# Startup weight placement and ordering of the squared-sum chain, plus new due points for post-processing the second window group's projections

A Trainium2 kernel in Tile, reviewed for correctness before it was run.

## The reference

~~~python
import math
import jax, jax.numpy as jnp
from jax import lax
import numpy as np
D_MODEL = 1024
BATCH = 1
SEQ = 1024
DEPTH = 1
HEAD_DIM = 64
A_HEADS = 8
A_KV_HEADS = 2
A_GROUP = A_HEADS // A_KV_HEADS
B_HEADS = 8
A_Q_W = A_HEADS * HEAD_DIM
A_KV_W = A_KV_HEADS * HEAD_DIM
B_W = B_HEADS * HEAD_DIM
MIX_W = A_Q_W + B_W
D_IN = A_Q_W + 2 * A_KV_W + 3 * B_W
WINDOW = 128
BLK = 128
ROPE_THETA = 500000.0
ROT_DIM = HEAD_DIM // 4
GRID_W = 64
NA_KH = 8
NA_KW = 16
D_FF = 2816
CONV_W = 3
EPS = 1e-6
kernel_name = "hybrid_window_gqa_neighbourhood_convffn"
def rmsnorm(x, g):
    xf = x.astype(jnp.float32)
    y = xf * lax.rsqrt(jnp.mean(xf * xf, axis=-1, keepdims=True) + EPS)
    return (y * g.astype(jnp.float32)).astype(x.dtype)
def partial_rope(t, cos, sin):
    half = ROT_DIM // 2
    x1 = t[..., :half]
    x2 = t[..., half:ROT_DIM]
    return jnp.concatenate([x1 * cos - x2 * sin, x2 * cos + x1 * sin, t[..., ROT_DIM:]], axis=-1)
def window_gqa_sink(q, k, v, sink):
    B, S = q.shape[0], q.shape[1]
    nb = S // BLK
    span = BLK + 2 * WINDOW
    scale = 1.0 / math.sqrt(HEAD_DIM)
    qb = q.reshape(B, nb, BLK, A_KV_HEADS, A_GROUP, HEAD_DIM)
    qb = jnp.moveaxis(qb, 1, 0)
    pad = ((0, 0), (WINDOW, WINDOW), (0, 0), (0, 0))
    kp = jnp.pad(k, pad)
    vp = jnp.pad(v, pad)
    sink_gr = sink.astype(jnp.float32).reshape(A_KV_HEADS, A_GROUP)[None, :, :, None]
    def block(args):
        q_i, i = args
        start = i * BLK
        k_i = lax.dynamic_slice_in_dim(kp, start, span, axis=1)
        v_i = lax.dynamic_slice_in_dim(vp, start, span, axis=1)
        s = jnp.einsum('bqgrd,bkgd->bgrqk', q_i, k_i).astype(jnp.float32) * scale
        qpos = i * BLK + jnp.arange(BLK)
        kpos = i * BLK - WINDOW + jnp.arange(span)
        valid = (jnp.abs(qpos[:, None] - kpos[None, :]) <= WINDOW) & (kpos[None, :] >= 0) & (kpos[None, :] < S)
        s = jnp.where(valid[None, None, None], s, -1e30)
        m = jnp.maximum(jnp.max(s, axis=-1), sink_gr)
        p = jnp.exp(s - m[..., None])
        denom = jnp.sum(p, axis=-1) + jnp.exp(sink_gr - m)
        o = jnp.einsum('bgrqk,bkgd->bgrqd', p.astype(v_i.dtype), v_i)
        o = o / denom[..., None].astype(o.dtype)
        return jnp.transpose(o, (0, 3, 1, 2, 4))
    out = lax.map(block, (qb, jnp.arange(nb, dtype=jnp.int32)))
    out = jnp.moveaxis(out, 0, 1)
    return out.reshape(B, S, A_Q_W)
def neighbourhood_attention(q, k, v, rpb):
    B, S = q.shape[0], q.shape[1]
    rows = S // GRID_W
    kh = min(NA_KH, rows)
    scale = 1.0 / math.sqrt(HEAD_DIM)
    cs = np.clip(np.arange(GRID_W) - NA_KW // 2, 0, GRID_W - NA_KW)
    col_idx = cs[:, None] + np.arange(NA_KW)[None, :]
    col_off = col_idx - np.arange(GRID_W)[:, None] + (NA_KW - 1)
    qg = jnp.moveaxis(q.reshape(B, rows, GRID_W, B_HEADS, HEAD_DIM), 1, 0)
    kg = k.reshape(B, rows, GRID_W, B_HEADS, HEAD_DIM)
    vg = v.reshape(B, rows, GRID_W, B_HEADS, HEAD_DIM)
    rpb32 = rpb.astype(jnp.float32)
    def row(args):
        q_r, r = args
        rs = jnp.clip(r - kh // 2, 0, rows - kh)
        k_rows = lax.dynamic_slice_in_dim(kg, rs, kh, axis=1)
        v_rows = lax.dynamic_slice_in_dim(vg, rs, kh, axis=1)
        k_win = k_rows[:, :, col_idx]
        v_win = v_rows[:, :, col_idx]
        row_off = rs + jnp.arange(kh) - r + (NA_KH - 1)
        bias = rpb32[:, row_off][:, :, col_off]
        bias = jnp.transpose(bias, (0, 2, 1, 3))
        s = jnp.einsum('bchd,bicjhd->bhcij', q_r, k_win).astype(jnp.float32) * scale + bias[None]
        p = jax.nn.softmax(s.reshape(B, B_HEADS, GRID_W, kh * NA_KW), axis=-1)
        p = p.reshape(B, B_HEADS, GRID_W, kh, NA_KW).astype(v_win.dtype)
        return jnp.einsum('bhcij,bicjhd->bchd', p, v_win)
    out = lax.map(row, (qg, jnp.arange(rows, dtype=jnp.int32)))
    out = jnp.moveaxis(out, 0, 1)
    return out.reshape(B, S, B_W)
def conv_gated_mlp(h, w_gate, w_up, conv_w, conv_b, w_down):
    g = jnp.einsum('bsd,df->bsf', h, w_gate)
    u = jnp.einsum('bsd,df->bsf', h, w_up)
    g = lax.conv_general_dilated(
        g, conv_w[:, None, :], window_strides=(1,),
        padding=((CONV_W // 2, CONV_W // 2),),
        dimension_numbers=('NWC', 'WIO', 'NWC'),
        feature_group_count=D_FF) + conv_b
    return jnp.einsum('bsf,fd->bsd', jax.nn.silu(g) * u, w_down)
def setup_inputs(seed: int = 0) -> dict:
    key = jax.random.key(seed)
    ks = jax.random.split(key, 16)
    f32 = jnp.float32
    nrm = lambda k, shape, s: jax.random.normal(k, shape, f32) * s
    return {
        "x": jax.random.normal(ks[0], (BATCH, SEQ, D_MODEL), f32),
        "norm_mix": 1.0 + nrm(ks[1], (DEPTH, D_MODEL), 0.02),
        "w_in": nrm(ks[2], (DEPTH, D_MODEL, D_IN), D_MODEL ** -0.5),
        "sink": nrm(ks[3], (DEPTH, A_HEADS), 0.5),
        "rpb": nrm(ks[4], (DEPTH, B_HEADS, 2 * NA_KH - 1, 2 * NA_KW - 1), 0.1),
        "norm_a": 1.0 + nrm(ks[5], (DEPTH, A_Q_W), 0.02),
        "norm_b": 1.0 + nrm(ks[6], (DEPTH, B_W), 0.02),
        "w_out": nrm(ks[7], (DEPTH, MIX_W, D_MODEL), MIX_W ** -0.5),
        "norm_ffn": 1.0 + nrm(ks[8], (DEPTH, D_MODEL), 0.02),
        "w_gate": nrm(ks[9], (DEPTH, D_MODEL, D_FF), D_MODEL ** -0.5),
        "w_up": nrm(ks[10], (DEPTH, D_MODEL, D_FF), D_MODEL ** -0.5),
        "conv_w": nrm(ks[11], (DEPTH, CONV_W, D_FF), CONV_W ** -0.5),
        "conv_b": nrm(ks[12], (DEPTH, D_FF), 0.02),
        "w_down": nrm(ks[13], (DEPTH, D_FF, D_MODEL), D_FF ** -0.5),
        "norm_final": 1.0 + nrm(ks[14], (D_MODEL,), 0.02),
    }
def reference(x, norm_mix, w_in, sink, rpb, norm_a, norm_b, w_out, norm_ffn,
              w_gate, w_up, conv_w, conv_b, w_down, norm_final):
    B, S = x.shape[0], x.shape[1]
    pos = jnp.arange(S, dtype=jnp.float32)
    inv_freq = ROPE_THETA ** (-jnp.arange(0, ROT_DIM, 2, dtype=jnp.float32) / ROT_DIM)
    ang = pos[:, None] * inv_freq[None, :]
    cos = jnp.cos(ang)[:, None, :].astype(x.dtype)
    sin = jnp.sin(ang)[:, None, :].astype(x.dtype)
    splits = np.cumsum([A_Q_W, A_KV_W, A_KV_W, B_W, B_W]).tolist()
    h = x
    for l in range(DEPTH):
        hn = rmsnorm(h, norm_mix[l])
        proj = jnp.einsum('bsd,de->bse', hn, w_in[l])
        qa, ka, va, qb, kb, vb = jnp.split(proj, splits, axis=-1)
        qa = partial_rope(qa.reshape(B, S, A_HEADS, HEAD_DIM), cos, sin)
        ka = partial_rope(ka.reshape(B, S, A_KV_HEADS, HEAD_DIM), cos, sin)
        va = va.reshape(B, S, A_KV_HEADS, HEAD_DIM)
        o_a = window_gqa_sink(qa, ka, va, sink[l])
        o_b = neighbourhood_attention(
            qb.reshape(B, S, B_HEADS, HEAD_DIM),
            kb.reshape(B, S, B_HEADS, HEAD_DIM),
            vb.reshape(B, S, B_HEADS, HEAD_DIM), rpb[l])
        mix = jnp.concatenate([rmsnorm(o_a, norm_a[l]), rmsnorm(o_b, norm_b[l])], axis=-1)
        h = h + jnp.einsum('bse,ed->bsd', mix, w_out[l])
        hn = rmsnorm(h, norm_ffn[l])
        h = h + conv_gated_mlp(hn, w_gate[l], w_up[l], conv_w[l], conv_b[l], w_down[l])
    return rmsnorm(h, norm_final)
_drawn_inputs = setup_inputs
def setup_inputs(seed=0):
    import zlib
    import numpy as np
    out = dict(_drawn_inputs(seed))
    spreads = {}
    factors = {'sink': 8.0,
     'norm_a': 5.099,
     'norm_b': 5.049,
     'norm_ffn': 5.244,
     'conv_b': 7.326,
     'norm_final': 2.87}
    for name, (base, spread) in spreads.items():
        noise = np.random.default_rng([zlib.crc32(name.encode()), seed]).standard_normal(out[name].shape)
        drawn = base * np.exp(spread * noise) if base else spread * noise
        out[name] = __import__('jax').numpy.asarray(drawn.astype(out[name].dtype))
    for name, factor in factors.items():
        out[name] = (out[name] * factor).astype(out[name].dtype)
    return out
~~~

## The kernel before

This version passed the check below.

Parts that the change does not touch are left out, as marked.

~~~python
from contextlib import ExitStack
import concourse.bass as bass
import concourse.tile as tile
from concourse import mybir
F32 = mybir.dt.float32
F32R = mybir.dt.float32r
F16 = mybir.dt.float16
I32 = mybir.dt.int32
AF = mybir.ActivationFunctionType
ALU = mybir.AluOpType
PSUM = bass.MemoryType.PSUM
D, S, HD = 1024, 1024, 64
KT = D // 128
NB = S // 128
HALF = 512
ROT = 16
DFF = 2816
FT = DFF // 128
GROUP = 4
EPS = 1e-6
MASKED = 1e30
LAG, LATE = 3, 13
FILL0, FILL1 = 22, 12
RATES = [45, 49, 22, 22, 22, 22, 20, 18, 16, 14]
AHEAD = 4
TURNED, PS, HLS, SPARE_A, LOWS = 3, 5, 1, (2, 5), 1
LEAD = 3
BIAS0, YS = 8, 1
T_AT = (0, 4)
PATH_A, PATH_B = "DPTT", ["QQTQQQTQ"] * 8
T_B, T_NEXT = (0, 3), (3,8)
SPARE_B = [(1, 3), (1, 3), (3,), ()]
WARM = 10
REST = 11
ROWS, GW, KH, KW = 16, 64, 8, 16
RPB_W = 2 * KW - 1
RPB_LEN = RPB_W * (2 * ROWS - 1)
RAW_LEN = RPB_W * (ROWS - 1) + 24
C_NMIX, C_NFFN, C_NFIN, C_NA, C_NB, C_CW, C_CB, C_SINK = 0, 8, 16, 24, 28, 32, 98, 120
C_END = 128
V_TOP, P_TOP, TINY = 2.0 ** 14, 2.0 ** 15, 1e-30
X_TOP, W_TOP, FAINT = 2.0 ** 7, 2.0 ** 13, 1e-24
W_ROOT = W_TOP * 2.0 ** 63
K_ID, K_MA, K_MB, K_SCALE, K_END = 0, 128, 512, 896, 897
def hybrid_layer(tc, xT, w_in, w_out, w_gate, w_up, w_down, small, sink, rpb, consts, rope, out):
    nc = tc.nc
    with ExitStack() as ctx:
        pool = lambda name, bufs, **kw: ctx.enter_context(tc.tile_pool(name=name, bufs=bufs, **kw))
# ... lines 49 to 52 left out
        inner = lambda name, bufs: attention_pools.enter_context(tc.tile_pool(name=name, bufs=bufs))
        wpool = inner("weights", 3)
        tpool = inner("temps", 4)
        apool = inner("att", 2)
        spool = inner("stats", 6)
        vpool = inner("values", 4)
        slots = {"xg": 16, "op": 14, "mix": 8, "rstd": 1}
        def big(name, tag, dt=F32):
            return lpool.tile([128, S], dt, name=name, tag=tag, bufs=slots[tag])
        def tmp(name, dt=F32, n=S):
            return tpool.tile([128, n], dt, name=name, tag="t", padded_shape=[128, S + 2])
        def pairs(name, tag):
            t = lpool.tile([128, 2 * S], F16, name=name, tag=tag, bufs=slots[tag])
            return [(t[:, S * i:S * i + HALF], t[:, S * i + HALF:S * i + S]) for i in range(2)]
        def bank(name, tag):
            return psum.tile([128, HALF], F32, name=name, tag=tag)
# ... lines 69 to 71 left out
        par = cpool.tile([128, C_END], F32, name="par")
        nc.scalar.dma_start(par[:, 0:C_SINK], small)
        ones = cpool.tile([128, 128], F32, name="ones")
        nc.gpsimd.memset(ones, 1.0 / D)
        eps = cpool.tile([128, 1], F32, name="eps")
        nc.gpsimd.memset(eps, EPS)
        p_top = cpool.tile([128, 1], F32, name="p_top")
        nc.gpsimd.memset(p_top, P_TOP)
        minus_half = cpool.tile([128, 4], F32, name="minus_half")
        nc.gpsimd.memset(minus_half, -0.5)
        cst = cpool.tile([128, K_END], F32, name="cst")
# ... lines 83 to 89 left out
        head = [[wpool.tile([128, 4, 128], dt, name="w0", tag=tag, bufs=n) for dt, tag, n in ((F32, "raw", 2), (F32R, "whi", 3), (F32R, "wlo", 3))] for _ in range(2)]
        for ks in (slice(0, 1), slice(1, 4)):
            for m, (raw, _, _) in enumerate(head):
                nc.scalar.dma_start(raw[:, ks], w_in[m, :, ks, :])
        xts = [load_x(0, 2), load_x(1, 2)]
        ctx.enter_context(tc.manual_schedule(engines={mybir.EngineType.PE}))
        warm = cpool.tile([128, 1], F32, name="warm")
        nc.scalar.activation(warm, eps, AF.Square)
        warm_ps = psum.tile([128, HALF], F32, name="warm_ps", tag="pt")
        for _ in range(WARM):
            nc.tensor.matmul(warm_ps[:, 0:128], ones, ones, start=True, stop=True)
        mark = {}
        def behind(*names):
            stack = ExitStack()
            for n in names:
                stack.enter_context(tc.issue_after(mark[n].ins))
            return stack
        def fetch_w(src):
            raw = wpool.tile([128, 4, 128], F32, name="raw", tag="raw", bufs=2)
            nc.sync.dma_start(raw, src)
            return raw
        def halve_w(raw):
            hi, lo = (wpool.tile([128, 4, 128], F32R, name=n, tag=n) for n in ("whi", "wlo"))
            mark["weights"] = nc.scalar.activation(hi, raw, AF.Copy)
            mark["weights low"] = (nc.gpsimd if mark.get("attention") else nc.vector).tensor_tensor(lo, raw, f32(hi[:, :, :]), op=ALU.subtract)
            return [(hi[:, j, :], lo[:, j, :]) for j in range(4)]
        def load_w(src):
            return halve_w(fetch_w(src))
        def load_w16(src):
            raw = fetch_w(src)
            hi, lo = (wpool.tile([128, 4, 128], F16, name=n, tag=n, padded_shape=[128, 8, 128]) for n in ("whi", "wlo"))
            nc.scalar.activation(hi, raw, AF.Copy, scale=wo_by)
            nc.vector.scalar_tensor_tensor(lo, raw, wo_by, hi, op0=ALU.mult, op1=ALU.subtract)
            return [(hi[:, j, :], lo[:, j, :]) for j in range(4)]
        def block(ps, w, x, h, first, last):
            nc.tensor.matmul(ps, w[0], x[0][:, tsl(h)], start=first, stop=False)
            nc.tensor.matmul(ps, w[0], x[1][:, tsl(h)], start=False, stop=False)
            nc.tensor.matmul(ps, w[1], x[0][:, tsl(h)], start=False, stop=last)
        def product16(ps, ws, xs, h):
            for i, (w, x) in enumerate(zip(ws, xs, strict=True)):
                for a, b in ((w[0], x[h][0]), (w[0], x[h][1]), (w[1], x[h][0])):
                    nc.tensor.matmul(ps, a, b, start=i == 0 and b is x[h][0] and a is w[0], stop=i == len(ws) - 1 and a is w[1])
                yield
        def product(ps, ws, xs, h):
            for i, (w, x) in enumerate(zip(ws, xs, strict=True)):
                block(ps, w, x, h, i == 0, i == len(ws) - 1)
                yield
        def split_scaled(src, scale, name, tag):
            hi, lo = big(name + "h", tag, F32R), big(name + "l", tag, F32R)
            nc.scalar.activation(hi, src, AF.Copy, scale=scale)
            nc.vector.scalar_tensor_tensor(lo, src, scale, f32(hi[:, :]), op0=ALU.mult, op1=ALU.subtract)
            return hi, lo
        def split16(src, tag):
            t = lpool.tile([128, 2 * S], F16, name="mg", tag=tag, bufs=slots[tag])
            v = t[:, :].rearrange("p (i s w) -> p i s w", i=2, s=2)
            x = src[:, :].rearrange("p (i w) -> p i w", i=2)
            nc.scalar.activation(v[:, :, 0], x, AF.Copy)
            nc.vector.tensor_tensor(v[:, :, 1], x, v[:, :, 0], op=ALU.subtract)
            return [(v[:, i, 0], v[:, i, 1]) for i in range(2)]
        def squares(tiles, halves=1, scales=None):
            acc = None
            n = S // halves
            for k, t in enumerate(tiles):
                s2 = tmp("sq")
                for i in range(halves):
                    cols = slice(i * n, (i + 1) * n)
                    nc.scalar.activation(s2[:, cols], t[:, cols], AF.Square, scale=scales[k] if scales else 1.0)
                    if acc is not None:
                        nc.vector.tensor_tensor(s2[:, cols], s2[:, cols], acc[:, cols], op=ALU.add)
                acc = s2
            return acc
        def inverse_power(sq, dim, tag):
            ps = bank("st", tag)
            for c in range(4):
                nc.tensor.transpose(ps[:, c * 128:(c + 1) * 128], sq[:, c * 128:(c + 1) * 128], ident)
            v = cpool.tile([128, 4], F32, name="v4", tag="v4", bufs=4)
            nc.vector.tensor_reduce(v, ps[:, :].rearrange("p (c w) -> p c w", w=128), axis=mybir.AxisListType.X, op=ALU.add)
            nc.vector.tensor_scalar(v, v, 1.0 / dim, EPS, op0=ALU.mult, op1=ALU.add)
            nc.gpsimd.tensor_tensor(v, v, minus_half, op=ALU.pow)
            return v
        def inverse_narrow(sqs, dim, tag, n=4):
            ps = bank("ss", tag)
            for i, sq in enumerate(sqs):
                for c in range(n):
                    nc.tensor.matmul(ps[:, c:c + 1], sq[:, c * 128:(c + 1) * 128], ones[:, 0:1], start=c == 0 and i == 0,
                                     stop=i == len(sqs) - 1, skip_group_check=True)
            v = cpool.tile([128, 4], F32, name="v4", tag="v4", bufs=4)
            nc.scalar.activation(v[:, 0:n], ps[:, 0:n], AF.Sqrt, bias=eps, scale=float(D) / dim)
            nc.vector.reciprocal(v[:, 0:n], v[:, 0:n])
            return v
# ... lines 180 to 186 left out
        def top(rows, tag, name):
            v, m = (cpool.tile([128, 1], F32, name=name + x, tag=name + x) for x in "vm")
# ... lines 189 to 198 left out
        def evacuate(t, ps, h, grid):
            if not grid:
                mark["copied"] = nc.vector.tensor_tensor(t[:, tsl(h)], ps, rstd1[:, tsl(h)], op=ALU.mult)
            else:
                v = lambda ap: ap.rearrange("p (r b c) -> p r b c", b=NB, c=8)
# ... lines 204 to 206 left out
        def rotate(t, n, order=()):
# ... lines 208 to 216 left out
            nc.vector.tensor_tensor(f[m], f[m], rc[m], op=ALU.mult)
            mark["turned"] = nc.vector.tensor_tensor(f[m], f[m], u[m], op=ALU.add)
            with behind(*order):
                back = [nc.sync.dma_start(rows(s), fold(s)) for s in range(2)]
            mark["back"] = back[1]
            mark.setdefault("first back", back[1])
        def split_pair(t, early=False):
            a, b = big("q", "op", F32R), big("q", "op", F32R)
            nc.scalar.activation(a, t, AF.Copy, scale=-HD ** -0.5)
            lo = t[:, :].bitcast(F32R)
            nc.vector.scalar_tensor_tensor(lo, t, -HD ** -0.5, f32(a[:, :]), op0=ALU.mult, op1=ALU.subtract)
# ... lines 228 to 265 left out
        gains, ups = cpool.tile([128, 8], F32, name="gains"), [None] * 8
# ... lines 267 to 269 left out
        def split_v(t, rows):
            n = rows.stop - rows.start
            top, down = (vpool.tile([128, 1], F32, name=x, tag=x) for x in ("top", "down"))
            up = cpool.tile([128, 1], F32, name="up", tag="up", bufs=6)
# ... lines 274 to 281 left out
            if mark.get("begun"):
                flat = tpool.tile([128, 2 * S], F16, name="vhl", tag="t", padded_shape=[128, 2 * S + 4])
# ... lines 284 to 347 left out
        def staged():
            if not stage:
                t = big("stage", "op").bitcast(F16)
                stage.extend(apool.tile([128, 3, 2, 128], F16, name="hl", tag=f"hl{i}", bufs=1) for i in range(HLS))
# ... lines 352 to 354 left out
        class Rows:
            def __init__(self, spare=False):
                pool, at = (lpool, dict(tag="mix", bufs=slots["mix"], padded_shape=[128, 2 * S])) if spare else (apool, dict(tag="turned", bufs=TURNED))
                self.tile = pool.tile([128, 1536], F16, name="turned", **at)[:, :].rearrange("p (b i s q) -> p b i s q", i=3, s=2, q=128)
            def softmax(self, path, j, ps, n, bias, nsink=None, skip=0):
                c = n // 128
                with tc.high_priority(offset=50):
                    p = apool.tile([128, 386], F32, name="p", tag="p", bufs=PS)
                    nm, sm = (spool.tile([128, 1], F32, name=x) for x in ("nm", "sm"))
                    if nsink is not None:
                        nc.gpsimd.tensor_copy(p[:, n:n + 1], nsink)
                    nc.vector.tensor_tensor_reduce(
                        out=apart(p[:, 0:n]), in0=apart(ps[:, 0:n]), in1=bias, scale=1.0, scalar=3e38 if nsink is None else nsink,
                        op0=ALU.add, op1=ALU.min, accum_out=nm)
                    e = n if nsink is None else n + 1
                    nc.scalar.activation(p[:, 0:e], p[:, 0:e], AF.Exp, bias=nm, scale=-1.0, accum_out=sm)
                    nc.vector.reciprocal(sm, sm)
                    x = apart(p[:, 0:n])
                    if path in "PT":
                        mark["scaled"] = nc.gpsimd.tensor_scalar(x, x, sm, P_TOP, op0=ALU.mult, op1=ALU.mult)
                    if path == "T":
                        return lambda: self.turn(j, p, c, skip)
# ... lines 377 to 381 left out
                    else:
                        by = spool.tile([128, 1], F32, name="by")
                        nc.vector.tensor_scalar(by, sm, P_TOP, None, op0=ALU.mult)
                        nc.scalar.activation(hi, x, AF.Copy, scale=by)
                        if path == "D":
                            nc.vector.scalar_tensor_tensor(lo, x, by, hi, op0=ALU.mult, op1=ALU.subtract)
                        else:
                            y = apart(apool.tile([128, 384], F32, name="y", tag="y", bufs=YS)[:, 0:n])
                            nc.gpsimd.tensor_scalar(y, x, sm, P_TOP, op0=ALU.mult, op1=ALU.mult)
                            nc.gpsimd.tensor_tensor(lo, y, hi, op=ALU.subtract)
                    mark["flip"] = nc.sync.dma_start(self.tile[:, j, skip:skip + c].rearrange("p i s q -> p (i s) q"), hl[:, 0:c], transpose=True)
            def turn(self, j, p, c, skip):
                ps = bank("pt", "pt")
# ... lines 395 to 400 left out
        def unit_window(g, b):
# ... lines 402 to 413 left out
            def v_step(i, k):
                def go():
                    if i + k == 0:
                        st["o"] = bank("o", "o")
                    for s in range(2):
                        nc.tensor.matmul(st["o"][:, 256 * k:256 * k + 256], va[g][:, cs[i]], st[k].tile[:, :, cs[i] - b + 1, s], start=i + k + s == 0,
                                         stop=s == 1 and i == len(cs) - 1, skip_group_check=True)
                    if k == 1 and i == len(cs) - 1:
                        leave()
                return go
            def leave():
                ot = apool.tile([128, 2, 128], F32, name="ot", tag="ot", bufs=1, padded_shape=[128, 4, 128])
                o4 = st["o"][:, :].rearrange("p (j w) -> p j w", w=128)
                for e in range(2):
                    me, other = slice(64 * e, 64 * e + 64), slice(64 - 64 * e, 128 - 64 * e)
                    nc.scalar.activation(ot[me], o4[other, e::2, :], AF.Copy)
                    if (g, b // 4) not in mixa:
                        mixa[g, b // 4] = big("mixa", "mix")
                    dst = mixa[g, b // 4][:, :].rearrange("p (i w) -> p i w", i=2)[me, :, b % 4 * 128:(b % 4 + 1) * 128]
                    nc.vector.tensor_tensor(dst, o4[me, e::2, :], ot[me, 0:2], op=ALU.add)
            return [q_step(j) for j in range(4)], [v_step(i, k) for k in range(2) for i in range(len(cs))], [lambda j=j: turn[j]() for j in range(4) if PATH_A[j] == "T"]
        def bias_tiles(h):
            raw = apool.tile([128, RAW_LEN], F32, name="rr", tag="rr", bufs=1)
            src = bass.AP(tensor=rpb.tensor, offset=rpb.offset + h * RPB_LEN, ap=[[RPB_W, ROWS], [1, 8], [1, RAW_LEN]])
            nc.sync.dma_start(raw, src)
            x = apool.tile([128, 5, 128], F32, name="xb", tag="xb")
            a = raw[:, 0:1]
            view = lambda d0, step, n: bass.AP(
                tensor=a.tensor, offset=a.offset + RAW_LEN - 1 - 8 * (d0 + 1),
# ... lines 443 to 446 left out
            xv = x[:, :, :].rearrange("p v (r c) -> p v r c", c=8)
            with behind(*["scaled"] * (h > 0)):
                nc.gpsimd.tensor_tensor(xv[:, 1:4], mk, view(-1, 1, 3), op=ALU.subtract)
                nc.gpsimd.tensor_tensor(xv[:, 0::4], far, view(-1, 2, 2), op=ALU.subtract)
            return x
        bias_of = {}
        def units_grid(h):
            st, turn = {"begun": [False, False]}, {}
            e = 64 * (h % 2)
            me, other = slice(e, e + 64), slice(64 - e, 128 - e)
            def q_step(b):
                def go():
                    if b == 0:
                        bias_of[h] = bias_of.pop(h, None) or bias_tiles(h)
                    if b == 4 and h < 7:
                        bias_of[h + 1] = bias_tiles(h + 1)
                    x = bias_of[h]
# ... lines 464 to 469 left out
            def v_step(c):
                def go():
                    if c == 0:
                        st["o"] = [bank("o", "o") for _ in range(2)]
                    for half in range(2):
# ... lines 475 to 479 left out
                        for k in pairs:
                            mine = [b for b in inb if b // 2 == k]
                            dst = st["o"][half][:, (mine[0] % 4) * 128:(mine[-1] % 4 + 1) * 128]
                            runs = st[k].tile[:, :, :, :, :].rearrange("p b i s q -> p (b i) s q")
                            k0 = 3 * (mine[0] % 2) + c - mine[0] + 1
                            for s in range(2):
                                nc.tensor.matmul(dst, vb[h][:, c], runs[:, k0:k0 + 2 * len(mine) - 1:2, s], start=not st["begun"][half],
                                                 stop=final and s == 1, skip_group_check=True)
                                st["begun"][half] = True
                        if final:
                            leave(half)
                return go
            def leave(half):
                i = 4 + h // 2
                if mix[i] is None:
                    mix[i] = big("mixb", "mix")
                ot = apool.tile([128, HALF], F32, name="ot", tag="ot", bufs=1)
                w = lambda ap: ap.rearrange("p (b r c) -> p b r c", r=ROWS, c=8)
                o = st["o"][half]
                nc.scalar.activation(ot[me], o[other], AF.Copy)
                dst = mix[i][me, :].rearrange("p (r b c) -> p b r c", b=NB, c=8)[:, 4 * half:4 * half + 4]
                nc.vector.tensor_tensor(dst, w(o[me, :]), w(ot[me, :]), op=ALU.add)
            chunks = [[0], [1, 2], [3, 4], [5, 6, 7]]
            later = lambda b: lambda: turn[b]()
# ... lines 504 to 506 left out
        class Project:
# ... lines 508 to 512 left out
            def load_rest(self):
                self.w += halve_w(self.raw)
            def run(self):
                self.t = tmp("t")
                if self.m < 17:
                    for h in range(2):
                        ps = bank("pj", "pj")
                        yield from product(ps, self.w, xg, h)
                        with tc.high_priority(offset=500), behind(*["low"] * (self.m == 3 and h == 1)):
                            evacuate(self.t, ps, h, self.grid)
                else:
                    ps = [bank("pj", "pj") for _ in range(2)]
                    for h, k in [(h, i - 3 * h) for i in range(KT + 3) for h in range(2) if 0 <= i - 3 * h < KT]:
                        block(ps[h], self.w[k], xg[k], h, k == 0, k == KT - 1)
                        yield
                        if h and k % 2:
                            part = split16(mixa[k // 4, k // 2 % 2], "xg")
                            for i in range(2):
                                mg[2 * (k // 4) + i] = (mg[2 * (k // 4) + i] or ()) + (part[i],)
                        if k == KT - 1:
                            with tc.high_priority(offset=500):
# ... lines 534 to 537 left out
        class OutA:
# ... lines 539 to 544 left out
            def run(self):
                d = self.d
                if d < 6:
                    h1[d] = big("h1", "mix" if d < 4 else "op")
                    xt = tmp("xr")
                    nc.sync.dma_start(xt, xT[d])
                else:
                    for e in range(d, KT):
                        if h1[e] is None:
                            h1[e] = big("h1", "op")
                            mark["xr"] = nc.sync.dma_start(h1[e], xT[e])
                    xt = h1[d]
                for h in range(2):
# ... lines 558 to 561 left out
            def post(self):
                pass
        xg, first = [None] * KT, [Project(0), Project(1)]
        def split_x(k, h):
            g = col(C_NMIX + k)
            hi, lo = (t[:, tsl(h)] for t in xg[k])
            nc.scalar.activation(hi, xts[k][:, tsl(h)], AF.Copy, scale=g)
            nc.vector.scalar_tensor_tensor(lo, xts[k][:, tsl(h)], g, f32(hi), op0=ALU.mult, op1=ALU.subtract)
        def first_w(ks):
# ... lines 571 to 576 left out
        first_w(slice(0, 1))
        split_x(0, 1)
        first_w(slice(1, 4))
        for h in range(2):
            split_x(1, h)
        for p, (_, hi, lo) in zip(first, head):
            p.w = [(hi[:, j, :], lo[:, j, :]) for j in range(4)]
        for k in range(2, 4):
            xts.append(load_x(k))
        for p in first:
            p.w += load_w(w_in[p.m, :, 4:8, :])
        for k in range(4, KT):
            xts.append(load_x(k))
        nc.sync.dma_start(cst, consts)
        nc.sync.dma_start(par[:, C_SINK:C_END], sink.partition_broadcast(128))
        nsink = cpool.tile([128, 8], F32, name="nsink")
        nc.vector.tensor_scalar(nsink, par[:, C_SINK:C_END], -1.0, None, op0=ALU.mult)
        quarters = lambda t: t[:, :].rearrange("p (a s w) -> p a s w", a=4, s=2)
        turns = quarters(big("turns", "mix"))
        rc, rs = turns[:, 0], turns[:, 1]
        nc.sync.dma_start(turns[:, 0:2], rope)
        t = quarters(big("f", "mix"))
        folded += [(t[:, 0], t[:, 1]), (t[:, 2], t[:, 3]), (turns[:, 2], turns[:, 3])]
        banks = [[bank("pj", "pj") for _ in range(2)], [bank("o", "o") for _ in range(2)]]
        acc = None
        for k in range(KT):
            if k > 1:
                xg[k] = split_scaled(xts[k], col(C_NMIX + k), "xg", "xg")
            for h in range(2):
                for p, ps in zip(first, banks):
                    block(ps[h], p.w[k], xg[k], h, k == 0, k == KT - 1)
        acc = squares(xts)
        jobs = [Project(m) for m in range(2, 18)] + [OutA(d) for d in range(KT)]
        third = jobs[0]
        raw, hi, lo = big("raw3", "mix"), big("whi3", "mix", F32R), big("wlo3", "mix", F32R)
        nc.sync.dma_start(raw, w_in[third.m].rearrange("p k c -> p (k c)"))
        nc.scalar.activation(hi, raw, AF.Copy)
        nc.vector.tensor_tensor(lo, raw, f32(hi[:, :]), op=ALU.subtract)
        third.w = [(hi[:, 128 * k:128 * k + 128], lo[:, 128 * k:128 * k + 128]) for k in range(KT)]
        third.t = big("t", "mix")
        ps3 = [bank("s", "s") for _ in range(2)]
        wo_rows = cpool.tile([128, KT], F32, name="wo_rows")
        mix_up, wo_by, wo_back = (cpool.tile([128, 1], F32, name=x) for x in ("mix_up", "wo_by", "wo_back"))
# ... lines 620 to 625 left out
        for d in range(KT):
            scan_out(d)
        HEAD = 4
        FH = FT // 2
        FO = [f for k in range(FH) for f in (k, k + FH)]
        scale_of, back_of, taps_of = {}, {}, {}
        head_rows = cpool.tile([128, 2 * HEAD], F32, name="head_rows")
        rstd1 = big("rstd1", "rstd")
        rest3 = (step for h in range(2) for step in product(ps3[h], third.w, xg, h))
        next(rest3)
        v1 = gains
        with tc.high_priority(offset=300):
            for h in range(2):
                sums1 = bank("st", "pt")
                for c in range(4):
                    nc.tensor.transpose(sums1[:, c * 128:(c + 1) * 128], acc[:, h * HALF + c * 128:h * HALF + (c + 1) * 128], ident)
                nc.vector.tensor_reduce(v1[:, 4 * h:4 * h + 4], sums1[:, :].rearrange("p (c w) -> p c w", w=128), axis=mybir.AxisListType.X, op=ALU.add)
            nc.vector.tensor_scalar(v1, v1, 1.0 / D, EPS, op0=ALU.mult, op1=ALU.add)
            nc.gpsimd.tensor_tensor(v1, v1, minus_half[:, 0:1].to_broadcast([128, 8]), op=ALU.pow)
            for _ in range(5):
                next(rest3)
            for h in range(2):
                mark["root"] = nc.scalar.activation(rstd1[:, tsl(h)], widen(v1[:, 4 * h:4 * h + 4], "pt"), AF.Copy)
        for p, ps in zip(first, banks):
            p.t = tmp("t")
            for h in range(2):
                evacuate(p.t, ps[h], h, False)
        for _ in rest3:
            pass
        for p in first:
            with tc.high_priority(offset=400), behind(*["turned"] * p.m):
                turn(p.m, p.t)
        for h in range(2):
            evacuate(third.t, ps3[h], h, False)
        with tc.high_priority(offset=400):
            with behind("turned", "first back"):
                turn(third.m, third.t)
            with behind("value"):
                nc.scalar.activation(warm, eps, AF.Exp)
            with behind("back"):
                postponed.pop()()
        mark["begun"] = True
        live = {"op": 0}
        needs = lambda m: 2 if m < 6 else 3 if m % 3 else 1
        waiting = []
        def make_stacks(job):
            with tc.high_priority(offset=400):
                stacks(job.m, job.t)
            done.add(job.m)
        def settle(age):
            while waiting and (len(waiting) > 1 or age >= (LATE if waiting[0].m == 3 else LAG)):
                m = waiting[0].m
                if live["op"] + needs(m) > slots["op"]:
                    break
                live["op"] += needs(m)
                with behind(*["stack", "low"] * (m == 3)):
                    waiting.pop(0).post()
        aux = {}
        def rest():
            for i, job in enumerate(jobs[1:]):
                if i + 2 < len(jobs):
                    with behind(*["stack"] * (i == 1)):
                        jobs[i + 2].load()
                for n, _ in enumerate(job.run()):
                    yield True
                    if i == 0:
                        if n == 8:
                            with behind("copied"):
                                for p in first:
                                    make_stacks(p)
                        continue
                    if n == REST and i + 2 < len(jobs):
                        jobs[i + 2].load_rest()
                    settle(n)
                    if (i, n) in aux:
                        aux[i, n]()
                if i == 0:
                    with behind("stack", "copied"):
                        with tc.high_priority(offset=500):
                            jobs[2].load_rest()
                    with behind("weights"):
                        make_stacks(third)
                if isinstance(job, Project):
                    waiting.append(job)
                while len(waiting) > 2:
                    settle(0)
                    if len(waiting) > 2:
                        yield False
        def square_a():
            acc = None
            for k in range(4):
                s2 = tmp("sq")
                for h in range(2):
                    nc.scalar.activation(s2[:, tsl(h)], mixed(k, h), AF.Square, scale=ups[k])
                    if acc is not None:
                        nc.vector.tensor_tensor(s2[:, tsl(h)], s2[:, tsl(h)], acc[:, tsl(h)], op=ALU.add)
                acc = s2
            norm["sq"] = acc
        def narrow_a(h):
            norm["v", h] = inverse_power(norm["sq"][:, tsl(h)], 512, "pt")
# ... lines 726 to 753 left out
        SCAN_OUT_AT, OUT_SCALES_AT = [], (8, 3)
# ... lines 755 to 757 left out
        aux[13, 3] = lambda: (wide_a(1), gains_up(0))
        filler = rest()
        live["op"] = 2 + sum(needs(m) for m in range(3))
        def fill(n):
            while n > 0 and next(filler, False):
                n -= 1
        units = []
# ... lines 765 to 768 left out
        for h in range(8):
            for i, (q, t, w) in enumerate(units_grid(h)):
                units.append((q, t, [6 + 3 * (h // 2), 7 + h + h // 2] if i == 0 else [], 1, w))
        mark["attention"] = False
        fill(FILL0)
        rates = RATES
# ... lines 775 to 843 left out
        def little(n, name, tag, bufs):
            if littles[1]:
                return littles[1].tile([128, n], F32, name=name, tag=tag, bufs=bufs)
# ... lines 847 to 896 left out
        W = {}
# ... lines 898 to 965 left out
        w_rows = fpool.tile([128, 2 * FT], F32, name="w_rows", tag="w_rows", bufs=1)
        spilled = [dram.tile([128, S], F32, name="h1d", tag=f"h1d{d}") for d in range(KT)]
        half = lambda name: fpool.tile([128, HALF], F32, name=name, tag="tt", bufs=8)
        def split_w(src, n, by):
            pad = [128, 4, 128]
            hi = fpool.tile([128, n, 128], F16, name="whi", tag="wh", bufs=9, padded_shape=pad)
            lo = fpool.tile([128, n, 128], F16, name="wlo", tag="wl", bufs=9, padded_shape=pad)
# ... lines 973 to 975 left out
        def load_raw(src, n):
            raw = fpool.tile([128, n, 128], F32, name="raw", tag="raw", bufs=3, padded_shape=[128, KT, 128])
            nc.sync.dma_start(raw, src)
            return raw
        def scan_rows(dst, src, n=KT):
            t = fpool.tile([128, n, 128], F32, name="scan", tag="scan", bufs=2, padded_shape=[128, KT, 128])
# ... lines 982 to 985 left out
        def weigh(f):
            i = FO.index(f)
            for j, src in enumerate((w_gate, w_up)):
                scan_rows(w_rows[:, 2 * i + j:2 * i + j + 1], src[f])
                yield
        def group(ps, ws, xs, first, last):
            for i, (w, x) in enumerate(zip(ws, xs, strict=True)):
                nc.tensor.matmul(ps, w[0], x[0], start=first and i == 0, stop=False, skip_group_check=True)
                nc.tensor.matmul(ps, w[0], x[1], start=False, stop=False, skip_group_check=True)
                nc.tensor.matmul(ps, w[1], x[0], start=False, stop=last and i == len(ws) - 1, skip_group_check=True)
        def operand(src, to):
            hi, lo = to
            nc.scalar.activation(hi, src, AF.Copy)
# ... lines 999 to 1003 left out
        B = {}
# ... lines 1005 to 1027 left out
        def inverse_root(h):
            v = cpool.tile([128, 4], F32, name="v4", tag="v4", bufs=4)
# ... lines 1030 to 1036 left out
        wsum = [fpool.tile([128, 4, 128], F32, name="ws", tag="tt", bufs=8) for _ in range(HEAD)]
# ... lines 1038 to 1058 left out
        for d in range(WO_EARLY, KT):
            if d % 2 == 0:
                t = fpool.tile([128, KT, 128], F32, name="raw", tag="raw", bufs=3)
# ... lines 1062 to 1091 left out
        class Weights:
# ... lines 1093 to 1107 left out
            def s1(self):
                self.t = fpool.tile([128, 4, 128], F32, name="ws", tag="tt", bufs=8)
# ... lines 1110 to 1117 left out
            def s3(self):
                s = fpool.tile([128, 4, 128], F32, name="ws", tag="tt", bufs=8)
# ... lines 1120 to 1127 left out
        class Gated:
            def __init__(self, f, y="o", z="s", home="mix"):
                self.home = home
                self.f, self.tags, self.gs = f, (y, z), None
# ... lines 1132 to 1169 left out
            def p4(self):
# ... lines 1171 to 1183 left out
                with tc.high_priority(offset=500 * (i == FT - 1)):
                    junk = fpool.tile([128, S], F32, name="junk", tag="junk", bufs=1)
                    nc.scalar.activation(junk, u, AF.Square, accum_out=x_rows[:, i:i + 1])
        FH = FT // 2
        X, first_of = {}, {}
        x_rows, d_rows = (fpool.tile([128, n], F32, name=x, tag=x, bufs=1) for x, n in (("x_rows", FT), ("d_rows", 3 * KT)))
# ... lines 1190 to 1207 left out
        def inverse(a, b):
            back = fpool.tile([128, 1], F32, name="back", tag="back", bufs=6)
# ... lines 1210 to 1212 left out
        def keep(t, *names):
            d = dram.tile([128, HALF * len(names)], F32, name="x", tag="x" + "_".join(f"{n}{k}" for n, k in names))
# ... lines 1215 to 1286 left out
        NP = KT // 2
        PARTS = [(0, 4), (4, 4), (8, 3)]
        PRODUCTS = [("11", "11"), ("12", "21"), ("s1", "t1"), ("s2", "t2"), ("s4", "22"), ("s3", "t3"), ("22", "t4")]
# ... lines 1290 to 1297 left out
        def down_raw(p, j, c):
# ... lines 1299 to 1304 left out
            else:
                raw = fpool.tile([128, 2, n, 128], F32, name="raw", tag="raw", bufs=3, padded_shape=[128, 2, 4, 128])
# ... lines 1307 to 1312 left out
        def down_weights(p, j, c):
# ... lines 1314 to 1316 left out
            if name[0] == "s":
# ... lines 1318 to 1323 left out
                if name == "s3":
                    src = fpool.tile([128, 4, 128], F32, name="ws", tag="tt", bufs=8)[:, 0:n]
# ... lines 1326 to 1421 left out
        at_res = lambda d, h, cols: res[d][:, h * HALF + cols.start:h * HALF + cols.stop]
        def add(d, h, ps, cols=whole):
            x = at_res(d, h, cols)
            nc.vector.scalar_tensor_tensor(x, ps[:, cols], x_back[1], x, op0=ALU.mult, op1=ALU.add)
# ... lines 1426 to 1431 left out
        APART = (2, 5)
        def scaled(d, h):
            x = res[d][:, tsl(h)]
            nc.scalar.activation(x, x, AF.Copy, scale=col(C_NFIN + d))
        def finish(h, v, cols=whole, split=False):
            n = (cols.stop - cols.start) // 128
            wide, again = widen(v, "pt", n), widen(v, "pt", n)
# ... lines 1439 to 1447 left out
        def leave(p, j, ps):
# ... lines 1449 to 1451 left out
            else:
                d, h = {1: (lo, 0), 2: (hi, 1), 3: (lo, 1), 4: (lo, 1), 5: (hi, 1), 6: (hi, 0)}[p]
                add(d, h, ps)
                if p in (1, 4, 5, 6):
                    square(d, h)
        def leave_quarter(j, ps, cols):
            x = at_res(j + NP, 0, cols)
            add(j + NP, 0, ps, cols)
# ... lines 1460 to 1466 left out
        X_AT = [[], [], [0], [1], [2], [3], [4], [5], [6], [7], [8], [9, 10]]
        X_FIRST = [[], [], [], [], [0], [1], [2], [3, 4], [5, 6], [7, 8], [9, 10], []]
# ... lines 1469 to 1526 left out
_ROT_ORDER = [0] * HD
# ... lines 1528 to 1589 left out
def kernel(**inputs):
# ... lines 1591 to 1595 left out
    for name, a in _layout(inputs).items():
        arrays[f"in_{name}_dram"] = a
        args.append(nc.dram_tensor(f"in_{name}_dram", a.shape, mybir.dt.from_np(a.dtype), kind="ExternalInput").ap())
    args.append(nc.dram_tensor("out_0_dram", (KT, 128, S), F32, kind="ExternalOutput").ap())
# ... lines 1600 to 1605 left out
~~~

## The change

The change removes a startup stall by putting the second half of one first-pair weight tile into a free "mix" slot, so it need not wait for a fourth slot of "whi"/"wlo". It holds the early additions of the squared sums behind the splits of x that feed the first matmuls, and gives PE two more steps of the third projection before the transposes of the sum. Post-processing of projections 3, 4 and 5 gets explicit due points, each queued on VectorE behind the latest finished window unit. The arithmetic is meant to stay identical; only placement and order change.

~~~diff
--- before.py
+++ after.py
@@ -18,9 +18,9 @@
 FT = DFF // 128
 GROUP = 4
 EPS = 1e-6
 MASKED = 1e30
-LAG, LATE = 3, 13
+LAG, DUE = 3, {3: (5, 10), 4: (6, 1), 5: (6, 7)}
 FILL0, FILL1 = 22, 12
 RATES = [45, 49, 22, 22, 22, 22, 20, 18, 16, 14]
 AHEAD = 4
 TURNED, PS, HLS, SPARE_A, LOWS = 3, 5, 1, (2, 5), 1
@@ -107,10 +107,10 @@
         def fetch_w(src):
             raw = wpool.tile([128, 4, 128], F32, name="raw", tag="raw", bufs=2)
             nc.sync.dma_start(raw, src)
             return raw
-        def halve_w(raw):
-            hi, lo = (wpool.tile([128, 4, 128], F32R, name=n, tag=n) for n in ("whi", "wlo"))
+        def halve_w(raw, to=None):
+            hi, lo = to or (wpool.tile([128, 4, 128], F32R, name=n, tag=n) for n in ("whi", "wlo"))
             mark["weights"] = nc.scalar.activation(hi, raw, AF.Copy)
             mark["weights low"] = (nc.gpsimd if mark.get("attention") else nc.vector).tensor_tensor(lo, raw, f32(hi[:, :, :]), op=ALU.subtract)
             return [(hi[:, j, :], lo[:, j, :]) for j in range(4)]
         def load_w(src):
@@ -136,9 +136,9 @@
                 yield
         def split_scaled(src, scale, name, tag):
             hi, lo = big(name + "h", tag, F32R), big(name + "l", tag, F32R)
             nc.scalar.activation(hi, src, AF.Copy, scale=scale)
-            nc.vector.scalar_tensor_tensor(lo, src, scale, f32(hi[:, :]), op0=ALU.mult, op1=ALU.subtract)
+            mark["split"] = nc.vector.scalar_tensor_tensor(lo, src, scale, f32(hi[:, :]), op0=ALU.mult, op1=ALU.subtract)
             return hi, lo
         def split16(src, tag):
             t = lpool.tile([128, 2 * S], F16, name="mg", tag=tag, bufs=slots[tag])
             v = t[:, :].rearrange("p (i s w) -> p i s w", i=2, s=2)
@@ -154,9 +154,10 @@
                 for i in range(halves):
                     cols = slice(i * n, (i + 1) * n)
                     nc.scalar.activation(s2[:, cols], t[:, cols], AF.Square, scale=scales[k] if scales else 1.0)
                     if acc is not None:
-                        nc.vector.tensor_tensor(s2[:, cols], s2[:, cols], acc[:, cols], op=ALU.add)
+                        with behind(*[n for n in ("x low %d" % (k + 2),) if n in mark and k < 5]):
+                            nc.vector.tensor_tensor(s2[:, cols], s2[:, cols], acc[:, cols], op=ALU.add)
                 acc = s2
             return acc
         def inverse_power(sq, dim, tag):
             ps = bank("st", tag)
@@ -429,9 +430,9 @@
                     nc.scalar.activation(ot[me], o4[other, e::2, :], AF.Copy)
                     if (g, b // 4) not in mixa:
                         mixa[g, b // 4] = big("mixa", "mix")
                     dst = mixa[g, b // 4][:, :].rearrange("p (i w) -> p i w", i=2)[me, :, b % 4 * 128:(b % 4 + 1) * 128]
-                    nc.vector.tensor_tensor(dst, o4[me, e::2, :], ot[me, 0:2], op=ALU.add)
+                    mark["left"] = nc.vector.tensor_tensor(dst, o4[me, e::2, :], ot[me, 0:2], op=ALU.add)
             return [q_step(j) for j in range(4)], [v_step(i, k) for k in range(2) for i in range(len(cs))], [lambda j=j: turn[j]() for j in range(4) if PATH_A[j] == "T"]
         def bias_tiles(h):
             raw = apool.tile([128, RAW_LEN], F32, name="rr", tag="rr", bufs=1)
             src = bass.AP(tensor=rpb.tensor, offset=rpb.offset + h * RPB_LEN, ap=[[RPB_W, ROWS], [1, 8], [1, RAW_LEN]])
@@ -582,10 +583,11 @@
         for p, (_, hi, lo) in zip(first, head):
             p.w = [(hi[:, j, :], lo[:, j, :]) for j in range(4)]
         for k in range(2, 4):
             xts.append(load_x(k))
-        for p in first:
-            p.w += load_w(w_in[p.m, :, 4:8, :])
+        first[0].w += load_w(w_in[first[0].m, :, 4:8, :])
+        rest = big("wrest", "mix", F32R)[:, :].rearrange("p (s k c) -> p s k c", s=2, c=128)
+        first[1].w += halve_w(fetch_w(w_in[first[1].m, :, 4:8, :]), (rest[:, 0], rest[:, 1]))
         for k in range(4, KT):
             xts.append(load_x(k))
         nc.sync.dma_start(cst, consts)
         nc.sync.dma_start(par[:, C_SINK:C_END], sink.partition_broadcast(128))
@@ -601,8 +603,9 @@
         acc = None
         for k in range(KT):
             if k > 1:
                 xg[k] = split_scaled(xts[k], col(C_NMIX + k), "xg", "xg")
+                mark["x low %d" % k] = mark["split"]
             for h in range(2):
                 for p, ps in zip(first, banks):
                     block(ps[h], p.w[k], xg[k], h, k == 0, k == KT - 1)
         acc = squares(xts)
@@ -631,9 +634,10 @@
         scale_of, back_of, taps_of = {}, {}, {}
         head_rows = cpool.tile([128, 2 * HEAD], F32, name="head_rows")
         rstd1 = big("rstd1", "rstd")
         rest3 = (step for h in range(2) for step in product(ps3[h], third.w, xg, h))
-        next(rest3)
+        for _ in range(3):
+            next(rest3)
         v1 = gains
         with tc.high_priority(offset=300):
             for h in range(2):
                 sums1 = bank("st", "pt")
@@ -671,15 +675,15 @@
         def make_stacks(job):
             with tc.high_priority(offset=400):
                 stacks(job.m, job.t)
             done.add(job.m)
-        def settle(age):
-            while waiting and (len(waiting) > 1 or age >= (LATE if waiting[0].m == 3 else LAG)):
+        def settle(at, n):
+            while waiting and (len(waiting) > 2 or (at, n) >= DUE.get(waiting[0].m, (at if len(waiting) > 1 else waiting[0].m + 1, 0 if len(waiting) > 1 else LAG))):
                 m = waiting[0].m
                 if live["op"] + needs(m) > slots["op"]:
                     break
                 live["op"] += needs(m)
-                with behind(*["stack", "low"] * (m == 3)):
+                with behind(*["left"] * (m < 6)):
                     waiting.pop(0).post()
         aux = {}
         def rest():
             for i, job in enumerate(jobs[1:]):
@@ -695,9 +699,9 @@
                                     make_stacks(p)
                         continue
                     if n == REST and i + 2 < len(jobs):
                         jobs[i + 2].load_rest()
-                    settle(n)
+                    settle(i + 3, n)
                     if (i, n) in aux:
                         aux[i, n]()
                 if i == 0:
                     with behind("stack", "copied"):
@@ -707,9 +711,9 @@
                         make_stacks(third)
                 if isinstance(job, Project):
                     waiting.append(job)
                 while len(waiting) > 2:
-                    settle(0)
+                    settle(i + 3, 0)
                     if len(waiting) > 2:
                         yield False
         def square_a():
             acc = None
~~~

## The check

The check is the build for the chip, then a run in the instruction-level simulator with its race detector on. The run must end, and the outputs must be finite and agree with the reference within bounds. The ways it can end:

A. it passes
B. a data race: two accesses to the same memory (SBUF, PSUM or DRAM) that nothing orders, a PSUM bank conflict among them
C. a semaphore race: a wait that different increments can meet, or an increment or clear that is not ordered with a wait and can change what the wait sees
D. deadlock or hang: instructions wait on each other for ever, whether the build finds the cycle, the simulator stops, or the run times out
E. NaN or inf turns up in an output or on the way
F. wrong values: finite, but they differ from the reference by more than the check allows
G. a read of memory that was never written or still holds another tile's data, or an access out of bounds
H. the build refuses the kernel: no space, an operand or instruction that the hardware rules do not allow, or a check of the builder such as low-precision accumulation
I. the chip stops the program with an error

## The review, before the run

**Due points and the "left" mark (least trusted).** `settle` now posts m = 3, 4, 5 under `behind(*["left"] * (m < 6))`. `behind` reads `mark[n].ins`, so a window unit must already have traced `leave()`.
- `at` is `i + 3`, which equals the running job's m, because `jobs[1]` is Project(3). Each projection below 17 yields 16 steps.
- The test at (5, 10) runs on the 44th `next`. `FILL0` takes 22, so if the first rate started right after it, this would be the 22nd of its 45, nearly four of eight units in.
- Each window unit owns two `Rows`. There are three "turned" slots plus a few spares, so the V steps can trail by only one or two units. The first `leave()` should therefore be traced before this point. The unit loop itself is not shown.
- m = 4 at (6, 1) and m = 5 at (6, 7) fall about 29 and 35 steps past `FILL0`, within the 45 of the first rate. The second group's operands are thus ready before that phase, though later than before.

**Waiting queue.** It holds [3], then [3, 4], then [4] after the first post, then [4, 5], then nothing. It never exceeds two here, so the `yield False` loop is not entered. For m ≥ 6 the default due point reproduces the old rule: at once if more than one waits, otherwise at `LAG` in the next job.

**"op" slots.** `live["op"]` starts at 2 + 6 = 8. Three posts of 2 bring it to 14, exactly `slots["op"]`, the same total as before. m = 6 still waits for a release.

**"t" slots (4).** t3, t4 and t5 now live together, and a "vhl" tile from a value post makes four. t6 is first written in `evacuate` after step 7 of job 6. That is traced after all three posts, so its wait is on work earlier in the trace. PE is in manual order, but nothing in those posts needs PE work traced later.

**"mix" slots (8).** Startup holds wrest, turns, f, raw3, whi3, wlo3 and third.t, which is seven. wrest is freed by the first pair's last matmuls, which need none of the later tiles. In the first window phase turns, f, two mixa tiles and the spare Rows fit. The first write of mixa therefore need not wait for the rotations that are now behind "left", so that possible cycle does not close. turns is released only about four filler steps later than before.

**wrest layout.** "p (s k c)" with s=2, c=128 gives k=4, and 2·4·128 = 1024 = S. `rest[:, 0]` and `rest[:, 1]` are [128, 4, 128] F32R views, and `halve_w` writes each fully before PE reads it. The later `def rest()` rebinds the name only after its use as a view.

**"whi"/"wlo" (3 bufs).** There is one allocation fewer, the order of the rest is kept, and the "raw" order is unchanged.

**Squared sums.** Additions k = 1..4 follow "x low 3" to "x low 6". These are VectorE instructions traced earlier, so the edges point backward in the trace. Square 7 waits for a "t" slot from addition 4, which waits for split 6. Split 6 needs only xts[6] and two of the 16 xg slots, so there is no cycle. A later call of `squares` would only add edges to old instructions.

**PE order and PSUM.** Three steps of `rest3` write an "s" bank, and the transposes go to "pt". The accumulation group was already open across those transposes, and 3 + 5 of its 16 steps are pulled before the final drain. Banks do not change.

**Races and numerics.** Tile derives the waits from accesses, and the dropped `behind("stack", "low")` was only an issue order. Products, splits and addition order are identical, so the values should match.

**Residual risk.** Hidden lines could still use `LATE` or call `settle` with one argument, or the unit loop could place the first `leave()` later than estimated.

A 0.79, B 0.02, C 0.01, D 0.08, E 0.01, F 0.02, G 0.02, H 0.04, I 0.01

Forecast: A

## The result

The version passed the check. It also gave the right result on a Trainium2 chip.

## Why

The evidence is two passing versions and their diff. No run with a part left out is shown, so the account below is read from the code.

**The mark for the posts.** `with behind(*["left"] * (m < 6))` looks up `mark["left"]`, which `leave()` of a window unit sets. The first such post is m = 3 at (5, 10). Projections 3 and 4 yield 16 steps each, and eleven steps of projection 5 precede the post, so it comes on the 44th `next`, well past the 22 of `FILL0`. The pass shows that a unit had left by then. A due point before the first `leave()` would have failed with a missing key while the kernel was built (not run). The edge points to a VectorE instruction already traced, so it leads backward in the trace. That instruction belongs to a window unit of the first group, which does not read the operands being posted. A cycle could then still close through a slot: the unit's `mixa` tile needs a "mix" slot while turns and f, which the review takes the posted rotations to use, still hold theirs. The review counts room for it; the hidden lines leave that count open, and the pass shows that no such cycle arose.

**Due points.** `at` is `i + 3`, the running projection's number. The posts fall at (5, 10), (6, 1) and (6, 7), in the order 3, 4, 5. The waiting list goes [3], [3, 4], [4], [4, 5], and empties, so `len(waiting) > 2` never has to force a post here. Had `settle` been given `i` without the 3, the points would have named jobs three later, and `len(waiting) > 2` would have forced the posts before them (not run).

**"op" slots.** `live["op"]` starts at 8, and three posts of 2 bring it to 14, equal to `slots["op"]`. The change moves the posts but leaves these numbers alone.

**"t" slots.** t5 is first written after step 7 of projection 5, before post 3, so t3, t4 and t5 are alive together. A value tile "vhl" can make four, the size of the pool. t6 is first written after step 7 of projection 6. The posts are traced before that write, so t6 waits only for earlier work. Had a tile beyond the fourth been first written ahead of the posts that free t3 to t5, it would have waited for work behind it (not run).

**The weights moved to "mix".** `big("wrest", "mix", F32R)` is 1024 words wide, and "p (s k c)" with s = 2 and c = 128 gives k = 4. `rest[:, 0]` and `rest[:, 1]` are therefore disjoint views of the shape that `halve_w` needs. Both are written whole before PE reads them at k = 4 to 7. With turns, f, raw3, whi3, wlo3 and third.t, the visible startup use of "mix" is seven of eight slots. The first pair's last matmuls free wrest, and they need none of the later "mix" tiles. The `def rest()` further down rebinds the name only after `first[1].w` holds the slices.

**Squared sums.** Additions 1 to 4 stand behind "x low 3" to "x low 6", all traced earlier on VectorE. Square 7 needs the "t" slot that addition 4 frees, and addition 4 waits for split 6. The eight x tiles need exactly 16 "xg" slots, and there are 16, so no split waits for one to be released. No visible edge leads back from a split to an addition.

**PE order.** Three steps of `rest3` and then five make the eight blocks of the first "s" bank. The transposes between them write "pt". Only the point of interleaving moves; each group keeps its own first and last matmul.

**Numbers.** The same products are summed in the same order, and the squares are added in the same order. Data waits still come from the accesses; the new edges only restrict issue order.

**Not settled.** The unit loop, `turn`, `post` and `load_x` are left out, so the exact unit at which post 3 lands, the full "mix" and "t" use, and the gain in time are not shown.

## On a chip

The Trainium skill's "VectorE: DVE Perf Modes" reports that on trn2 a VectorE instruction can read stale data from the one before it unless a semaphore or another VectorE instruction stands between, or strict ordering is forced. The new edges only order issue, so the data waits must come from the tracked accesses. The reported chip run gave the right result, but nothing shown says how many runs or which inputs that covers.

## The review in hindsight

The review was right. The deciding step was the placement of the first delayed post: "The test at (5, 10) runs on the 44th `next`", which put the lookup of `mark["left"]` well after `FILL0`. The slot counts answered the visible routes to a deadlock: "op" reaching exactly 14, "t" exactly four with t6 traced after the posts, seven of eight "mix" slots at startup, and room in "mix" for the first `mixa` tiles.

Its figure of "nearly four of eight units in" took 45 from `RATES` as spread over the eight units of the first phase, which the visible code does not show. The review said so with "The unit loop itself is not shown", and kept 0.08 for a deadlock and 0.04 for a refused build. The pass confirms that the mark existed in time, not that estimate.

## What to carry to other kernels

When work is delayed behind a mark, count generator steps to show that the mark is set before the lookup and that the marked instruction does not depend on the delayed work, whether through data or through a slot that the delayed work must free. Then recount every tag whose tiles now live longer, and check that the next tile of a full tag is first written after the work that frees a slot. When a tile moves to another tag, check its view's shape and dtype, and count what else holds that tag at the time.
